# A change to a kernel

A Trainium2 kernel in raw Bass. Each change is traced through the code before it is run; then its result is given, and at the end why.

## The inputs

From the reference program:

~~~python
D_MODEL = 1024
BATCH = 1
SEQ = 512
DEPTH = 2
N_A_LAYERS = DEPTH // 2
N_B_LAYERS = DEPTH - N_A_LAYERS
SSM_GROUP = 16
SSM_GROUPS = D_MODEL // SSM_GROUP
SSM_STATE = 64
SSM_CHUNK = 128
DT_MIN = 1e-3
DT_MAX = 1e-1
HEAD_DIM = 64
N_HEADS = D_MODEL // HEAD_DIM
N_KV_HEADS = N_HEADS // 4
GQA_GROUP = N_HEADS // N_KV_HEADS
WINDOW = 128
ATTN_BLOCK = 128
ROPE_THETA = 500000.0
ROT_DIM = HEAD_DIM // 4
D_FF = 4 * D_MODEL
PLE_DIM = 256
RMS_EPS = 1e-6
NEG_INF = -1e30
RET_HEADS = 8
RET_DK = 64
RET_DV = 128
RET_CHUNK = 128
CONV_W = 1024
CONV_K = 3
MLA_HEADS = 8
MLA_NOPE = 128
MLA_ROPE = 64
MLA_DV = 128
Q_LORA = 384
KV_LORA = 256
ROPE_BASE = 10000.0
EPS = 1e-6
N_EVEN = (DEPTH + 1) // 2
N_ODD = DEPTH // 2
RET_QK = RET_HEADS * RET_DK
RET_V = RET_HEADS * RET_DV
EVEN_SPLITS = (RET_QK, RET_QK, RET_V, RET_V, CONV_W, CONV_W, CONV_W, CONV_W)
EVEN_IN = sum(EVEN_SPLITS)
EVEN_MIX = RET_V + CONV_W
MLA_QK = MLA_NOPE + MLA_ROPE
MLA_V = MLA_HEADS * MLA_DV
def setup_inputs(seed=0):
    out = dict(first_inputs(seed))
    for name, value in second_inputs(seed + 1).items():
        if name != "x":
            out[name + "_2"] = value
    return out
def setup_inputs(seed=0):
    import zlib
    import numpy as np
    out = dict(_drawn_inputs(seed))
    spreads = {}
    factors = {'norm_mix': 3.442,
     'ssm_lambda_re': 8.0,
     'kv_norm': 5.161,
     'attn_sinks': 3.323,
     'norm_ple': 8.0,
     'post_norm_2': 2.852,
     'even_conv_b_2': 8.0,
     'ret_gn_2': 5.016,
     'q_a_norm_2': 8.0,
     'kv_a_norm_2': 4.708}
    for name, (base, spread) in spreads.items():
        noise = np.random.default_rng([zlib.crc32(name.encode()), seed]).standard_normal(out[name].shape)
        drawn = base * np.exp(spread * noise) if base else spread * noise
        out[name] = __import__('jax').numpy.asarray(drawn.astype(out[name].dtype))
    for name, factor in factors.items():
        out[name] = (out[name] * factor).astype(out[name].dtype)
    return out
~~~

## The kernel

This version passes the check below. Parts that the changes do not touch are left out, as marked.

~~~python
from contextlib import ExitStack
import numpy as np
import concourse.bass as bass
from concourse import mybir
F32 = mybir.dt.float32
FR = mybir.dt.float32r
I32 = mybir.dt.int32
ALU = mybir.AluOpType
ACT = mybir.ActivationFunctionType
AX_X = mybir.AxisListType.X
P = 128
TOK = 512
D = 1024
KT = D // P
# ... lines 15 to 27 left out
HD, NKV, GQA, WIN = 64, 4, 4, 128
NB = TOK // P
# ... lines 30 to 33 left out
SLOTS = 4
# ... lines 35 to 45 left out
S0, SEG0, OUT0, NSTR, SEGS = {}, {}, {}, {}, {}
# ... lines 47 to 66 left out
GC = {}
# ... lines 68 to 70 left out
    GC[_name] = slice(_c, _c + _n)
    _c += _n
NGC = _c
# ... lines 74 to 79 left out
class Chain:
    def __init__(self, eng, sem):
        self.eng, self.sem, self.n, self.at = eng, sem, 0, None
    def now(self):
        return self.n if self.at is None else self.n + self.at[0] * self.at[1]
    def link(self, ins):
        ins.then_inc(self.sem, 1)
        self.n += 1
        self.eng.wait_ge(self.sem, self.now())
    def each(self, i, per):
        self.at, self.first = (i, per), self.n
    def done(self, count):
        assert self.n - self.first == self.at[1], (self.n - self.first, self.at[1])
        self.n, self.at = self.first + self.at[1] * count, None
def program(nc, a):
    with ExitStack() as top:
        def sem(name):
            return top.enter_context(nc.semaphore(name))
        def area(stack, name, shape, dt=F32):
            return stack.enter_context(nc.sbuf_tensor(name, shape, dt))
        ps = top.enter_context(nc.psum_tensor("ps", [P, 8, 512], F32))
        NRM, SX, SY, SZ = 4, 5, 6, 7
        raw = area(top, "raw", [P, RING, D])
        cst = area(top, "cst", [P, NCC])
        gp = area(top, "gp", [P, NGC])
# ... lines 105 to 141 left out
        with ExitStack() as p0:
            X = {"P": tuple(area(p0, "P" + part, [P, 2, TOK], FR) for part in "hl")}
# ... lines 144 to 152 left out
        cols = area(main, "cols", [P, 64])
        def pair(stack, name, tiles=KT):
            X[name] = (area(stack, name + "h", [P, tiles, TOK], FR), area(stack, name + "l", [P, tiles, TOK], FR))
        pair(main, "A")
        with ExitStack() as st:
            pair(st, "C")
            with ExitStack() as st2:
                pair(st2, "B")
                ple = area(st2, "ple", [P, KT, TOK])
            with ExitStack() as st2:
                yfm = area(st2, "yfm", [P, KT, ST, NC])
            with ExitStack() as st2:
                q1 = area(st2, "q1", [P, 8, TOK])
                k1 = area(st2, "k1", [P, 2, TOK + P])
                kv1 = area(st2, "kv1", [P, 4, TOK])
                v1 = area(st2, "v1", [P, NB, 256])
                rope1 = area(st2, "rope1", [P, 2, TOK])
# ... lines 170 to 175 stand in the diff
                v2 = area(st2, "v2", [P, NB, D])
                sgr = area(st2, "sgr", [P, KT, TOK])
                cu = area(st2, "cu", [P, TOK + 2])
                cy = area(st2, "cy", [P, TOK])
            with ExitStack() as st2:
                ybuf = area(st2, "ybuf", [P, KT, TOK])
# ... lines 182 to 188 stand in the diff
            qn = area(st, "qn", [P, MH, TOK])
            kn = area(st, "kn", [P, MH, TOK])
            qr = area(st, "qr", [P, 4, TOK])
            kr = area(st, "kr", [P, TOK])
            v3 = area(st, "v3", [P, NB, D])
            cm = area(st, "cm", [P, TOK])
            sm3 = area(st, "sm3", [P, SLOTS, TOK])
            with ExitStack() as st2:
                pair(st2, "L", 5)
            with ExitStack() as st2:
                sg3 = area(st2, "sg3", [P, KT, TOK])
# ... lines 200 to 217 left out
        rope_done = sem("rope_done")
# ... lines 219 to 228 left out
        c_ready = sem("c_ready")
        u_gain, turns, w_ready = sem("u_gain"), sem("turns"), sem("w_ready")
        e_ready, e_used, et_ps, et_sb, v_ps, v_sb, vp, d_ready, z_ready, zp, s_ready = (
            sem(n) for n in ("e_ready", "e_used", "et_ps", "et_sb", "v_ps", "v_sb", "vp", "d_ready", "z_ready", "zp", "s_ready"))
        k_out = sem("k_out")
        kst_ready, t_zero, g_ready, y_ps, yg_ready = (sem(n) for n in ("kst_ready", "t_zero", "g_ready", "y_ps", "yg_ready"))
# ... lines 235 to 240 stand in the diff
            return cst[:, CC[name]]
        def gain(name, m):
            return gp[:, GC[name].start + m:GC[name].start + m + 1]
# ... lines 244 to 249 stand in the diff
        p_raw = tab[:, M8 - 16:M8, :].rearrange("p (k a) c -> p k (a c)", k=2)
        squares = (sq, cy)
        def over(x, axis, n):
            x = x.unsqueeze(axis)
            shape = list(x.shape)
            shape[axis] = n
            return x.to_broadcast(shape)
        def by_group(x):
            return x.rearrange("p (g h) -> p g h", h=GH)
        def matrices(eng, ch, out, tr, pw, pi, first, x, z, gs, op):
            def pws(p):
                return over(p[:, first:first + ST, gs].rearrange("p r g -> p g r"), 3, GH)
            def mat(x):
                return over(x[:, gs, :], 2, ST)
# ... lines 264 to 270 left out
        def output_matrices(eng, ch, sl, scratch):
            gs = slice(sl * SG, (sl + 1) * SG)
            return matrices(eng, ch, out_place(sl).rearrange("p g n -> p (g n)"), scratch, pwr, pwi, 1, by_group(bC[:, 0, :]), by_group(bC[:, 1, :]), gs, ALU.subtract)
        finpre = cols[:, 0:KT]
# ... lines 275 to 277 left out
        def _(sp):
            sp.dma_start(lam[:, :, :], a["lam"]).then_inc(in_lam, 16)
            sp.dma_start(cst[:, :], a["cst"]).then_inc(in_cst, 16)
            sp.dma_start(gp[:, :], a["gp"]).then_inc(in_cst, 16)
# ... lines 282 to 354 left out
                nc.gpsimd.tensor_tensor(X["P"][1][:, k, :], p_raw[:, k, :], X["P"][0][:, k, :].bitcast(F32), ALU.subtract).then_inc(x_lo, 1)
# ... lines 356 to 361 left out
        def _(act):
# ... lines 363 to 366 left out
            def split_strip(t, seg, slot=None, turn=None):
# ... lines 368 to 372 left out
                nc.scalar.activation(whi[:, slot, :], raw[:, slot, :], ACT.Copy).then_inc(hi_ready, 1)
            def ahead(name, l):
                t = S0[name] + l + LEAD
                if t < NS:
                    split_strip(t, SEG0[name] + SEGS[name] * l)
# ... lines 378 to 385 left out
            def high(dst, m, src, scale=None):
                if scale is None:
                    nc.scalar.activation(X[dst][0][:, m, :], src, ACT.Copy).then_inc(x_hi, 1)
                else:
                    nc.scalar.activation(X[dst][0][:, m, :], src, ACT.Copy, scale=scale).then_inc(x_hi, 1)
                xs[0] += 1
            def root(n):
                nrm[0] += 1
                act.wait_ge(nrm_ps, nrm[0])
                nc.scalar.activation(std[:, :], ps[:, NRM, :], ACT.Sqrt, bias=eps, scale=1.0 / n).then_inc(nrm_std, 1)
# ... lines 396 to 402 left out
            nc.scalar.activation(tab[:, 8, :], tab[:, 7, :], ACT.Sin, bias=C("halfpi"), scale=-1.0).then_inc(tabs, 1)
# ... lines 404 to 410 left out
            def rotations(q):
# ... lines 412 to 415 left out
                nc.scalar.activation(Wc[:, gs, :], Wc[:, gs, :], ACT.Sin, bias=C("halfpi"), scale=-2 * PI_IN).then_inc(w_ready, 1)
# ... lines 417 to 419 left out
            nc.scalar.activation(ssum[:, 1, :], ssum[:, 0, :], ACT.Sqrt, bias=eps, scale=1.0 / D).then_inc(std_x, 1)
            for sl in range(NSL):
                if sl:
                    act.wait_ge(v_ps, sl)
                for half in range(2):
                    act.wait_ge(et_ps, 2 * sl + half + 1)
                    nc.scalar.copy(ET[:, 4 * half:4 * half + 4, :], ps[:, 2 + half, :].rearrange("p (g n) -> p g n", g=4)).then_inc(et_sb, 1)
                if sl in (NSL // 2, NSL - 1):
                    b = int(sl == NSL - 1)
                    act.wait_ge(e_used, NSL // 2 * (b + 1))
                    nc.scalar.copy(kst[:, b, :, :].rearrange("p h g -> p g h"), by_group(ps[:, b, :])).then_inc(k_out, 1)
# ... lines 431 to 433 left out
                nc.scalar.copy(vsb[:, :], ps[:, SX, :]).then_inc(v_sb, 1)
                nc.scalar.copy(dec[:, :, 1:NC], over(tab[:, M8, sl * SG:(sl + 1) * SG], 2, NC - 1)).then_inc(d_ready, 1)
# ... lines 436 to 461 left out
            for m in range(KT):
                act.wait_ge(in_y[[sl >= m for sl in LAST_BACK].index(True)], 16 * SG)
                nc.scalar.activation(X["A"][0][:, m, :].rearrange("p (c t) -> p c t", t=ST),
                                     yfm[:, m, :, :].rearrange("p t c -> p c t"), ACT.Copy).then_inc(x_hi, 1)
# ... lines 466 to 476 left out
            def mlp(layer):
                root(D)
                for kind, c in (("up", 0), ("up", 1), ("down", 0), ("up", 2), ("down", 1), ("up", 3), ("down", 2), ("down", 3)):
# ... lines 480 to 493 left out
                    else:
                        for m in range(KT):
                            ahead(name, m)
                            act.wait_ge(evac, OUT0[name] + m + 1)
                            high("B", m, h[:, m, :], gain(f"ple{layer}", m))
                            answer(nc.scalar.activation(sq[:, :], h[:, m, :], ACT.Square))
            def gate(layer):
                ahead(f"gate{layer}", 0)
                root(D)
                for m in range(KT):
                    act.wait_ge(evac, OUT0[f"gate{layer}"] + m + 1)
                    answer(nc.scalar.activation(sg[:, :], ev[:, 0, :], ACT.Sigmoid))
                    if m + 1 < KT:
                        ahead(f"gate{layer}", m + 1)
                    asked()
                    if layer == 0:
                        high("A", m, h[:, m, :], gain("kvn", m))
                        high("C", m, h[:, m, :], gain("mix1", m))
                    else:
                        high("C", m, h[:, m, :], finpre[:, m:m + 1])
                        nc.scalar.activation(cy[:, :], h[:, m, :], ACT.Square, scale=gain("fin", m))
# ... lines 515 to 520 left out
            act.dma_start(msk1[:, :, :], a["msk1"]).then_inc(in_a1, 16)
            root(D)
            for l in range(NSTR["kv"]):
                ahead("kv", l)
            for l in range(2):
                ahead("q", l)
            for j in range(2):
                act.wait_ge(vt_ps, j + 1)
                nc.scalar.copy(v1[:, :, j * P:(j + 1) * P], ps[:, NRM, :].rearrange("p (n d) -> p n d", n=NB)).then_inc(vt_done, 1)
# ... lines 530 to 555 stand in the diff
            for k in range(2):
                high("C", k, (sq, acc)[k][:, :])
            for m in range(KT):
                ahead("wo", m)
                act.wait_ge(evac, OUT0["wo"] + m + 1)
                high("B", m, h[:, m, :], gain("mlp1", m))
                answer(nc.scalar.activation(sq[:, :], h[:, m, :], ACT.Square))
            for l in range(2):
                ahead("proj1", l)
# ... lines 565 to 567 left out
            for l in range(2):
                ahead("even", l)
# ... lines 570 to 572 left out
            nc.scalar.activation(std[:, :], sq[:, :], ACT.Sqrt, bias=eps, scale=1.0 / D).then_inc(nrm_std, 1)
            for l in range(2, 8):
                ahead("even", l)
            def value(n, dst, m, bank=SZ):
                act.wait_ge(vt_ps, n + 1)
                nc.scalar.copy(dst[:, :, m * P:(m + 1) * P], ps[:, bank, :].rearrange("p (n d) -> p n d", n=NB)).then_inc(vt_done, 1)
            for m in range(8):
                ahead("even", 8 + m)
# ... lines 581 to 583 left out
            for m in range(8):
                ahead("even", 16 + m)
# ... lines 586 to 646 left out
            def exp3(un):
                n, q0 = (un % NB + 1) * P, 8 * (un % SLOTS)
                asked()
                answer(nc.scalar.activation(sm3[:, un % SLOTS, 0:n], sm3[:, un % SLOTS, 0:n], ACT.Exp, bias=cols[:, q0 + 1:q0 + 2],
                                            scale=MSCALE, accum_out=cols[:, q0 + 2:q0 + 3]))
# ... lines 652 to 656 left out
            for un in range(U3):
# ... lines 658 to 660 left out
                act.wait_ge(pt_ps, U1 + un + 1)
                nc.scalar.copy(ev[:, un % 2, 0:n], ps[:, 2 + un % 2, 0:n]).then_inc(pt_ready, 1)
# ... lines 663 to 675 left out
        def _(pe):
# ... lines 677 to 703 left out
                        last = nc.tensor.transpose(ps[:, 2 + half, g * P:(g + 1) * P], E[:, sl % 2, 4 * half + g, :], C("ident"))
# ... lines 705 to 755 left out
            def strip_part(name, l, part, x):
                slot = (S0[name] + l) % RING
                if part == 0:
                    pe.wait_ge(lo_ready, S0[name] + l + 1)
                    pe.wait_ge(evac, OUT0[name] + l)
                for k in (2 * part, 2 * part + 1):
                    last = product(slot, k, NRM, X[x][0][:, k, :], X[x][1][:, k, :], k == 0, k == KT - 1)
                if part == 3:
                    last.then_inc(seg_done, 1)
# ... lines 765 to 778 left out
            def norm(src=None, bank=NRM):
                nrm[0] += 1
                pe.wait_ge(ssq_ready, nrm[0])
                nc.tensor.matmul(ps[:, bank, :], C("ones"), acc[:, :] if src is None else src, start=True, stop=True).then_inc(nrm_ps, 1)
# ... lines 783 to 789 left out
            def partners(n, perm, src, bank):
                nc.tensor.matmul(ps[:, bank, :], C(perm), src, start=True, stop=True).then_inc(rope_ps, 1)
            def transposes(src, bank, n=NB):
                for k in range(n):
                    last = nc.tensor.transpose(ps[:, bank, k * P:(k + 1) * P], src[:, k * P:(k + 1) * P], C("ident"))
# ... lines 795 to 797 left out
            strips("glu", "A", XT["y"], n=16)
            mlp(0)
            strips("kv", "A", XT["kvq"], 2, n=NSTR["kv"], between=norm)
            strip("q", 0, 0, "C", XT["kvq"] + 1, 2)
            pe.wait_ge(evac, OUT0["q"] + 1)
            partners(0, "perm1", kv1[:, 0, :], SX)
            partners(1, "perm1", kv1[:, 1, :], SY)
            for j in range(2):
                if j:
                    pe.wait_ge(vt_done, j)
                transposes(kv1[:, 2 + j, :], NRM).then_inc(vt_ps, 1)
            partners(2, "perm1", q1[:, 0, :], SZ)
# ... lines 810 to 864 stand in the diff
            mlp(1)
            def even(l):
                strip("even", l, l, "C", XT["even"])
            for l in range(8):
                even(l)
                if l == 1:
                    norm()
                    norm(acc2, SX)
            for m in range(8):
                even(8 + m)
                if m >= 2:
                    pe.wait_ge(rope_done, 10 + m - 1)
                partners(10 + m, "perm2", (q2 if m < 4 else k2)[:, m % 4, :], SX + m % 2)
# ... lines 878 to 885 left out
            with pe.Fori(0, 8 // RING) as i:
                for j in range(RING):
                    strip("even", 16 + RING * i + j, 16 + j, "C", XT["even"])
            pe.wait_ge(rope_done, 18)
            pe.wait_ge(vt_done, 10)
            def ret_scores(jp):
# ... lines 892 to 894 left out
                transposes(k2[:, jp, :], SX).then_inc(rk_ps, 1)
                for b in range(2):
                    r = slice(64 * b, 64 * b + 64)
# ... lines 898 to 933 left out
            with pe.Fori(0, 2) as i:
                for j in range(8):
# ... lines 936 to 939 left out
                    x, xt = ("A", XT["conv"]) if j % 2 == 0 else ("C", XT["ret"])
# ... lines 941 to 946 left out
            for l in range(NSTR["odd"]):
                strip("odd", l, l, "A", XT["odd"], each=None if l else add_squares)
                if l == 1:
                    pe.wait_ge(evac, OUT0["odd"] + 1)
                    partners(18, "perm2", kr[:, :], SX)
                if l == 4:
                    norm()
            for l in range(NSTR["qb"]):
                short_strip("qb", l, 2, 3, "L", XT["lat"])
            norm()
            for l in range(NSTR["kvb"]):
                short_strip("kvb", l, 4, 2, "L", XT["lat"], 3)
                pe.wait_ge(evac, OUT0["kvb"])
                if l >= 2:
                    pe.wait_ge(rope_done, 18 + l)
                partners(19 + l, "perm2", qr[:, l, :], SX + l % 2)
            for m in range(8):
# ... lines 964 to 966 left out
                else:
                    pe.wait_ge(vt_done, 10)
                transposes(sm3[:, m % SLOTS, :], (SZ, NRM)[m % 2]).then_inc(vt_ps, 1)
            pe.wait_ge(evac, OUT0["mgate"])
            def scores3(un):
                hh, n = un // NB, un % NB
# ... lines 973 to 979 stand in the diff
            def values3(un):
                hh, n = un // NB, un % NB
                pe.wait_ge(pt_ready, U1 + un + 1)
                if n == 0 and hh >= 2:
                    pe.wait_ge(o_out, hh - 1)
                for kb in range(n + 1):
                    last = nc.tensor.matmul(ps[:, SX + hh % 2, n * P:(n + 1) * P], v3[:, kb, hh * P:(hh + 1) * P], ev[:, un % 2, kb * P:(kb + 1) * P],
                                            start=(kb == 0), stop=(kb == n))
                if n == NB - 1:
                    last.then_inc(o_ps, 1)
# ... lines 990 to 992 left out
            for un in range(U3):
                strip_part("mgate", un // 4, un % 4, "A")
                if un + 3 < U3:
                    scores3(un + 3)
                pe.wait_ge(p_ready, U1 + un + 1)
                if un >= 2:
                    pe.wait_ge(pt_ready, U1 + un - 1)
                transposes(sm3[:, un % SLOTS, :], 2 + un % 2, un % NB + 1).then_inc(pt_ps, 1)
# ... lines 1001 to 1003 left out
            strips("oout", "C", XT["oo"])
            norm()
        @block.vector
        def _(dve):
# ... lines 1008 to 1080 left out
            V.tensor_scalar(bC[:, 0, :], bC[:, 0, :], C("sgn"), None, ALU.mult).then_inc(c_ready, 1)
            def gc(x):
                return x.rearrange("p (g c) -> p g c", g=SG)
            def scan(sl):
# ... lines 1085 to 1092 left out
                V.tensor_tensor_scan(z2[:, :], dec[:, :, :].rearrange("p g c -> p (g c)"), z1[:, :], 0.0, ALU.mult, ALU.add).then_inc(z_ready, 1)
# ... lines 1094 to 1101 left out
            def inputs(sl):
# ... lines 1103 to 1108 left out
                matrices(V, ch, E[:, sl % 2, :, :].rearrange("p g n -> p (g n)"), bt[:, :], pEr, sEi, 0, b1, b2, gs, ALU.add).then_inc(e_ready, 1)
# ... lines 1110 to 1119 left out
            V.tensor_reduce(ssum[:, 0, :], ps[:, NRM, :].rearrange("p (g c) -> p c g", c=NC), AX_X, ALU.add).then_inc(ss_x, 1)
# ... lines 1121 to 1124 left out
            V.tensor_tensor(u[:, :, :], u[:, :, :], over(ssum[:, 2, :], 1, GR), ALU.mult).then_inc(u_ready, 1)
# ... lines 1126 to 1129 left out
            for sl in range(NSL):
                if sl in (NSL // 2, NSL - 1):
                    b = int(sl == NSL - 1)
                    dve.wait_ge(k_out, b + 1)
                    V.tensor_tensor(kst[0:GH, b, :, :], kst[0:GH, b, :, :], skip[:, b, :, :], ALU.add).then_inc(kst_ready, 1)
# ... lines 1135 to 1140 left out
            def ask(ins):
                ins.then_inc(to_act, 1)
                asks[0] += 1
            def answered():
                given[0] += 1
                dve.wait_ge(to_dve, given[0])
# ... lines 1147 to 1150 left out
            def low(dst, m, src, g=None):
                xs[0] += 1
                dve.wait_ge(x_hi, xs[0])
                hi, lo = X[dst][0][:, m, :].bitcast(F32), X[dst][1][:, m, :]
                if g is None:
                    V.tensor_tensor(lo, src, hi, ALU.subtract).then_inc(x_lo, 1)
                else:
                    V.scalar_tensor_tensor(lo, src, g, hi, ALU.mult, ALU.subtract).then_inc(x_lo, 1)
# ... lines 1159 to 1162 left out
            def add_square(last):
                dve.wait_ge(acc_add, adds[0])
                V.tensor_tensor(acc[:, :], acc[:, :], sq[:, :], ALU.add).then_inc(ssq_ready if last else acc_add, 1)
# ... lines 1166 to 1170 left out
            def scaled(name, o, dst, ends=1, at=None, by=None):
                out_ready(name, o, ends)
                V.tensor_tensor(dst, bank(name, o) if at is None else ps[:, at, :], (rstd if by is None else by)[:, :], ALU.mult).then_inc(evac, 1)
            def rotate(n, src, dst, part_bank, cos, sin, s1, s2):
# ... lines 1175 to 1177 left out
                V.tensor_tensor(dst, s1, s2, ALU.add).then_inc(rope_done, 1)
# ... lines 1179 to 1181 left out
            for m in range(4):
                out_ready("proj0", m)
                V.tensor_copy(ple[:, m, :], ps[:, NRM + m, :]).then_inc(evac, 1)
# ... lines 1185 to 1192 left out
            for m in range(KT):
# ... lines 1194 to 1198 left out
                V.tensor_tensor(X["A"][1][:, m, :].rearrange("p (c t) -> p c t", t=ST), yfm[:, m, :, :].rearrange("p t c -> p c t"),
                                X["A"][0][:, m, :].bitcast(F32).rearrange("p (c t) -> p c t", t=ST), ALU.subtract).then_inc(x_lo, 1)
# ... lines 1201 to 1217 left out
            def mlp(layer):
                root()
                for kind, c in (("up", 0), ("up", 1), ("down", 0), ("up", 2), ("down", 1), ("up", 3), ("down", 2), ("down", 3)):
# ... lines 1221 to 1231 left out
                    elif c < CHUNKS - 1:
                        with dve.Fori(0, 8 // RING) as i:
                            for j in range(RING):
                                o = RING * i + j
                                dve.wait_ge(seg_done, SEG0[name] + o + 1)
                                V.tensor_tensor(h[:, o, :], bank(name, j), h[:, o, :], ALU.add).then_inc(evac, 1)
                    else:
                        dve.wait_ge(evac, OUT0[name])
                        start_sum()
                        for m in range(KT):
                            out_ready(name, m)
                            V.tensor_tensor(h[:, m, :], bank(name, m), h[:, m, :], ALU.add).then_inc(evac, 1)
# ... lines 1244 to 1247 left out
            def gate(layer):
                name = f"gate{layer}"
                if layer == 1:
                    ch.link(V.tensor_tensor(finpre, gp[:, GC["fin"]], gp[:, GC["pre0"]], ALU.mult))
# ... lines 1252 to 1255 left out
                def finish(m):
                    if layer == 0:
                        low("A", m, h[:, m, :], gain("kvn", m))
                        low("C", m, h[:, m, :], gain("mix1", m))
                        answered()
                        add_square(m == KT - 1)
                    else:
                        low("C", m, h[:, m, :], finpre[:, m:m + 1])
                        answered()
                        add_square(m == KT - 1)
                        last = V.tensor_tensor(acc2, acc2, cy[:, :], ALU.add)
# ... lines 1267 to 1270 left out
                for m in range(KT + 1):
                    if m < KT:
                        scaled(name, m, ev[:, 0, :])
                    if m:
                        finish(m - 1)
                    if m < KT:
                        answered()
                        ch.link(V.tensor_tensor(ev[:, 1, :], sg[:, :], ple[:, m, :], ALU.mult))
                        ask(V.tensor_tensor(h[:, m, :], h[:, m, :], ev[:, 1, :], ALU.add))
                        dve.wait_ge(to_act, asks[0])
            mlp(0)
            gate(0)
# ... lines 1283 to 1288 stand in the diff
            dve.wait_ge(evac, OUT0["q"] + 1)
            dve.wait_ge(in_a1, 32)
            rc, rs = rope1[:, 0, :], rope1[:, 1, :]
            for j in range(2):
                rotate(j, kv1[:, j, :], k1[:, j, P:], ps[:, SX + j, :], rc, rs, ev[:, 0, :], ev[:, 1, :])
# ... lines 1294 to 1334 stand in the diff
                low("C", k, (sq, acc)[k][:, :])
            dve.wait_ge(x_lo, xs[0])
            start_sum()
            for m in range(KT):
                out_ready("wo", m)
                V.tensor_tensor(h[:, m, :], bank("wo", m), h[:, m, :], ALU.add).then_inc(evac, 1)
                dve.wait_ge(evac, OUT0["wo"] + m + 1)
                low("B", m, h[:, m, :], gain("mlp1", m))
                answered()
# ... lines 1344 to 1352 left out
            ch.link(V.tensor_tensor(sq[:, :], ps[:, SX, :], rstd[:, :], ALU.mult))
            V.tensor_copy(sgr[:, KT - 1, :], rstd[:, :])
            ask(V.tensor_tensor(sq[:, :], sq[:, :], rstd[:, :], ALU.mult))
            dve.wait_ge(nrm_std, nrm[0])
            ch.link(V.reciprocal(sq[:, :], std[:, :]))
            ch.link(V.tensor_tensor(rstd[:, :], rstd[:, :], sq[:, :], ALU.mult))
            for o in range(8):
                scaled("even", o, (q2 if o < 4 else k2)[:, o % 4, :])
            for m in range(KT):
                last = V.scalar_tensor_tensor(h[:, m, :], h[:, m, :], gain("fin", m), sgr[:, KT - 1, :], ALU.mult, ALU.mult)
            ch.link(last)
            V.memset(cu[:, 0:2], 0.0)
            for m in range(8):
# ... lines 1366 to 1372 left out
                dve.wait_ge(rope_done, 10 + m + 1)
# ... lines 1374 to 1384 left out
            def masked_scores(jp, b):
# ... lines 1386 to 1388 left out
                V.tensor_tensor(by_chunk(ev[:, 1, :]), by_chunk(ps[:, (SZ, SY)[b], :]), over(rmask[:, hh, :], 1, NB), ALU.mult).then_inc(rs_sb, 1)
# ... lines 1390 to 1409 left out
            def head_out(jp, b):
# ... lines 1411 to 1415 left out
                V.scalar_tensor_tensor(sgr[:, hh, :], std[:, :], gain("gn", hh), sgr[:, hh, :], ALU.mult, ALU.mult).then_inc(r_out, 1)
# ... lines 1417 to 1471 left out
            scaled("odd", 0, kr[:, :])
            start_sum()
            for m in range(5):
                scaled("odd", 1 + m, kn[:, m, :])
                answered()
                add_square(m in (2, 4))
                low("L", m, kn[:, m, :], gain("qa", m) if m < 3 else gain("kva", m - 3))
                if m == 1:
                    rotate(18, kr[:, :], kr[:, :], ps[:, SX, :], rcos[:, :], rsin[:, :], ev[:, 0, :], ev[:, 1, :])
# ... lines 1481 to 1483 left out
            dve.wait_ge(rope_done, 19)
            root(sg)
            for o in range(12):
                scaled("qb", o, qn[:, o, :] if o < 8 else qr[:, o - 8, :], by=sg)
            root(sq)
            dve.wait_ge(x_lo, xs[0])
            for l in range(NSTR["kvb"]):
                for q in range(4):
                    o = 4 * l + q
                    if o < 8:
                        scaled("kvb", o, kn[:, o, :], by=sq)
                    else:
                        if o >= 8 + SLOTS:
                            dve.wait_ge(vt_ps, 10 + o - 8 - SLOTS + 1)
                        scaled("kvb", o, sm3[:, o % SLOTS, :], by=sq)
                rotate(19 + l, qr[:, l, :], qr[:, l, :], ps[:, SX + l % 2, :], rcos[:, :], rsin[:, :], ev[:, 0, :], ev[:, 1, :])
                dve.wait_ge(rope_done, 20 + l)
            dve.wait_ge(evac, OUT0["mgate"])
            dve.wait_ge(vt_ps, 18)
# ... lines 1503 to 1511 stand in the diff
                n, q0 = (un % NB + 1) * P, 8 * (un % SLOTS)
                answered()
                ch.link(V.reciprocal(cols[:, q0 + 3:q0 + 4], cols[:, q0 + 2:q0 + 3]))
                V.tensor_scalar(sm3[:, un % SLOTS, 0:n], sm3[:, un % SLOTS, 0:n], cols[:, q0 + 3:q0 + 4], None, ALU.mult).then_inc(p_ready, 1)
            def gated(hh):
                dve.wait_ge(o_ps, KT + hh + 1)
                dve.wait_ge(silu_done, 8 + hh + 1)
                V.tensor_tensor(sg[:, :], ps[:, SX + hh % 2, :], sg3[:, hh, :], ALU.mult).then_inc(o_out, 1)
            masked_max3(0)
            masked_max3(1)
            for un in range(U3):
                if un + 2 < U3:
                    if un + 2 >= SLOTS:
                        dve.wait_ge(pt_ps, U1 + un + 3 - SLOTS)
# ... lines 1526 to 1529 left out
                if un % NB == 2 and un > NB:
                    low("C", un // NB - 1, sg[:, :])
                if un % NB == NB - 1:
                    scaled("mgate", un // NB, sg3[:, un // NB, :], at=NRM)
            gated(MH - 1)
            dve.wait_ge(o_out, MH)
            low("C", MH - 1, sg[:, :])
# ... lines 1537 to 1539 left out
def constants():
    f = np.float32
    cst = np.zeros((P, NCC), f)
    cst[:, CC["ident"]] = np.eye(P)
# ... lines 1544 to 1565 left out
    rmask = np.where(rel[:, None, :] >= 0, np.exp(lg[None, :, None] * np.maximum(rel, 0)[:, None, :]), 0.0) * RDK ** -0.5
# ... lines 1567 to 1588 left out
def layouts(v):
# ... lines 1590 to 1617 left out
    def cols(x):
# ... lines 1619 to 1652 left out
~~~

## The check

Each version is built for the chip and then run in the instruction-level simulator with its race detector on. The run must end, and the outputs must be finite and agree with the reference within bounds. A version can fail by a data race, a semaphore race, a deadlock, NaN or inf, wrong values, a read of memory that it has not written, or a refusal by the build. The simulator fills memory that was never written with NaN and refuses most reads of bytes that still belong to an earlier tile. The race detector takes semaphore waits and drains, with what follows from them, as order. Queue order serves between TensorE's matmuls and transposes, except in the row-tile case below; on another engine it does not order a compute instruction's write after an earlier compute instruction's read, whatever the distance. It also counts as data races, when nothing orders them, two engines on one PSUM bank and 32-partition quadrant, reads included; two matmuls from different row tiles of one tiling mode into one bank and quadrant; and two Pool instructions in which different Q7 cores both read or both write the same 16 partitions, the cores being counted from each operand's start partition. A wait on an engine's compute instruction covers its earlier compute instructions. Most reads of SBUF or PSUM bytes last written under another tensor's name are refused, padding included.

## Change 1, to the kernel above

~~~diff
--- before.py
+++ after.py
@@ -170,6 +170,7 @@
                 msk1 = area(st2, "msk1", [P, 3, 256])
                 sm1 = area(st2, "sm1", [P, SLOTS, 2, 256])
                 pt1 = area(st2, "pt1", [P, 2, 512])
+                nsink = area(st2, "nsink", [P, 16])
             with ExitStack() as st2:
                 q2 = area(st2, "q2", [P, 4, TOK])
                 k2 = area(st2, "k2", [P, 4, TOK])
@@ -182,7 +183,7 @@
         with ExitStack() as st2:
             for k in ("C",):
                 area(st2, "pad_c", [P, 2 * KT * TOK])
-            area(st2, "pad_b", [P, 3 * KT * TOK + SLOTS * TOK // 2 + 8])
+            area(st2, "pad_b", [P, 3 * KT * TOK + SLOTS * TOK // 2 + 24])
             rmask = area(st2, "rmask", [P, RH, P])
             xi = area(st2, "xi", [P, 4, P])
         with ExitStack() as st:
@@ -235,6 +236,7 @@
         toep = [sem("toep0"), sem("toep1")]
         y_out = [sem("y_out0"), sem("y_out1")]
         sc_ps, sc_out, p_ready, pt_ps, pt_ready, o_ps, o_out = (sem(n) for n in ("sc_ps", "sc_out", "p_ready", "pt_ps", "pt_ready", "o_ps", "o_out"))
+        rc_ready = sem("rc_ready")
         rk_ps, rs_ps, rk_sb, rs_sb, rkv_ps, rpv, r_ps, r_out = (
             sem(n) for n in ("rk_ps", "rs_ps", "rk_sb", "rs_sb", "rkv_ps", "rpv", "r_ps", "r_out"))
         def C(name):
@@ -244,6 +246,7 @@
         eps = C("eps")
         M8 = 20
         U1 = 8 * 2 * 2
+        PAIRS = U1 // 2
         U3 = MH * NB
         MSCALE = float(MN + MR) ** -0.5
         LAT_K = {"qb": 3, "kvb": 2}
@@ -530,26 +533,36 @@
             act.dma_start(sq[:, :], a["p"][1, :, 0, :]).then_inc(in_p, 16)
             act.dma_start(acc[:, :], a["p"][1, :, 1, :]).then_inc(in_p, 16)
             def exp1(un):
-                b, q0 = un // 2 % 2, 16 * (un % SLOTS)
-                sink = gain("sink", un // 4 * 2 + b)
+                q0 = 16 * (un % SLOTS)
+                sink = gain("sink", un // 4 * 2 + un % 2)
                 asked()
                 for n in range(2):
                     nc.scalar.activation(sm1[:, un % SLOTS, n, :], sm1[:, un % SLOTS, n, :], ACT.Exp, bias=cols[:, q0 + 4 + n:q0 + 5 + n],
                                          scale=float(HD) ** -0.5, accum_out=cols[:, q0 + 6 + n:q0 + 7 + n])
                 answer(nc.scalar.activation(cols[:, q0 + 8:q0 + 10], cols[:, q0 + 4:q0 + 6], ACT.Exp, bias=sink))
+            def norm1(un):
+                q0 = 16 * (un % SLOTS)
+                for n in range(2):
+                    last = nc.scalar.activation(sm1[:, un % SLOTS, n, :], sm1[:, un % SLOTS, n, :], ACT.Copy, scale=cols[:, q0 + 12 + n:q0 + 13 + n])
+                last.then_inc(p_ready, 1)
             exp1(0)
             exp1(1)
-            for un in range(U1):
-                if un + 2 < U1:
-                    exp1(un + 2)
-                act.wait_ge(pt_ps, un + 1)
-                nc.scalar.copy(pt1[:, un % 2, :], ps[:, 2 + un % 2, :]).then_inc(pt_ready, 1)
-                if un % 4 == 1 and un > 4:
-                    m = un // 4 - 1
-                    act.wait_ge(o_ps, m + 1)
-                    high("A", m, ps[:, SX + m % 2, :])
-                if un % 4 == 2 and un // 4 + 2 < NSTR["q"]:
-                    ahead("q", un // 4 + 2)
+            for pair in range(PAIRS):
+                m = pair // 2
+                act.wait_ge(rc_ready, pair + 1)
+                for un in (2 * pair, 2 * pair + 1):
+                    norm1(un)
+                if pair + 1 < PAIRS:
+                    exp1(2 * pair + 2)
+                    exp1(2 * pair + 3)
+                for un in (2 * pair, 2 * pair + 1):
+                    act.wait_ge(pt_ps, un + 1)
+                    nc.scalar.copy(pt1[:, un % 2, :], ps[:, 2 + un % 2, :]).then_inc(pt_ready, 1)
+                if pair % 2 == 1 and m:
+                    act.wait_ge(o_ps, m)
+                    high("A", m - 1, ps[:, SX + (m - 1) % 2, :])
+                if pair % 2 == 1 and m + 2 < NSTR["q"]:
+                    ahead("q", m + 2)
             act.wait_ge(o_ps, KT)
             high("A", KT - 1, ps[:, SX + (KT - 1) % 2, :])
             act.wait_ge(in_p, 48)
@@ -810,55 +823,60 @@
             pe.wait_ge(vt_done, 2)
             for part in range(4):
                 strip_part("q", 1, part, "C")
-            def scores1(un):
-                m, b, r = un // 4, un // 2 % 2, slice(64 * (un // 2 % 2), 64 * (un // 2 % 2) + 64)
+            def scores1(pair):
+                m = pair // 2
                 pe.wait_ge(rope_done, 3 + m)
-                if un >= 2:
-                    pe.wait_ge(sc_out, un - 1)
+                if pair:
+                    pe.wait_ge(sc_out, pair)
                 for k in range(2):
-                    n = un % 2 * 2 + k
-                    last = nc.tensor.matmul(ps[:, un % 2, k * 256:(k + 1) * 256], q1[r, m, n * P:(n + 1) * P],
-                                            k1[r, m // 4, n * P:(n + 2) * P], start=True, stop=True)
+                    n = pair % 2 * 2 + k
+                    for b in range(2):
+                        r = slice(64 * b, 64 * b + 64)
+                        last = nc.tensor.matmul(ps[:, b, k * 256:(k + 1) * 256], q1[r, m, n * P:(n + 1) * P],
+                                                k1[r, m // 4, n * P:(n + 2) * P], start=True, stop=True)
                 last.then_inc(sc_ps, 1)
-            def values1(un):
-                m, b = un // 4, un // 2 % 2
-                r = slice(64 * b, 64 * b + 64)
-                pe.wait_ge(pt_ready, un + 1)
-                if un == 0:
+            def values1(pair):
+                m = pair // 2
+                pe.wait_ge(pt_ready, 2 * pair + 2)
+                if pair == 0:
                     pe.wait_ge(vt_done, 2)
-                if un % 4 == 0 and m >= 2:
+                if pair % 2 == 0 and m >= 2:
                     pe.wait_ge(x_lo, XT["o"] + m - 1)
                 for k in range(2):
-                    n = un % 2 * 2 + k
+                    n = pair % 2 * 2 + k
                     for kb in range(2):
                         if n + kb == 0:
                             continue
-                        v = v1[:, n + kb - 1, m // 4 * P + 64 * b:m // 4 * P + 64 * b + 64]
-                        last = nc.tensor.matmul(ps[r, SX + m % 2, n * P:(n + 1) * P], v, pt1[:, un % 2, (2 * k + kb) * P:(2 * k + kb + 1) * P],
-                                                start=(kb == 0 or n == 0), stop=(kb == 1))
-                if un % 4 == 3:
+                        for b in range(2):
+                            v = v1[:, n + kb - 1, m // 4 * P + 64 * b:m // 4 * P + 64 * b + 64]
+                            last = nc.tensor.matmul(ps[64 * b:64 * b + 64, SX + m % 2, n * P:(n + 1) * P], v,
+                                                    pt1[:, b, (2 * k + kb) * P:(2 * k + kb + 1) * P], start=(kb == 0 or n == 0), stop=(kb == 1))
+                if pair % 2 == 1:
                     last.then_inc(o_ps, 1)
-            for un in range(3):
-                scores1(un)
-            for un in range(U1):
-                m = un // 4
-                if m + 2 < KT:
-                    strip_part("q", m + 2, un % 4, "C")
-                if un % 4 == 0 and m + 1 < KT:
+            scores1(0)
+            scores1(1)
+            for pair in range(PAIRS):
+                m = pair // 2
+                if pair % 2 == 0 and m + 1 < KT:
                     pe.wait_ge(rope_done, 3 + m)
                     pe.wait_ge(evac, OUT0["q"] + m + 2)
                     partners(3 + m, "perm1", q1[:, m + 1, :], SZ)
-                if un + 3 < U1:
-                    scores1(un + 3)
-                pe.wait_ge(p_ready, un + 1)
-                if un >= 2:
-                    pe.wait_ge(pt_ready, un - 1)
-                for k in range(4):
-                    last = nc.tensor.transpose(ps[:, 2 + un % 2, k * P:(k + 1) * P], sm1[:, un % SLOTS, k // 2, k % 2 * P:(k % 2 + 1) * P], C("ident"))
-                last.then_inc(pt_ps, 1)
-                if un:
-                    values1(un - 1)
-            values1(U1 - 1)
+                if m + 2 < KT:
+                    strip_part("q", m + 2, 2 * (pair % 2), "C")
+                if pair:
+                    values1(pair - 1)
+                for un in (2 * pair, 2 * pair + 1):
+                    pe.wait_ge(p_ready, un + 1)
+                    if un >= 2:
+                        pe.wait_ge(pt_ready, un - 1)
+                    for k in range(4):
+                        last = nc.tensor.transpose(ps[:, 2 + un % 2, k * P:(k + 1) * P], sm1[:, un % SLOTS, k // 2, k % 2 * P:(k % 2 + 1) * P], C("ident"))
+                    last.then_inc(pt_ps, 1)
+                if m + 2 < KT:
+                    strip_part("q", m + 2, 2 * (pair % 2) + 1, "C")
+                if pair + 2 < PAIRS:
+                    scores1(pair + 2)
+            values1(PAIRS - 1)
             strips("wo", "A", XT["o"])
             for l in range(2):
                 short_strip("proj1", l, 4, 2, "C", XT["p1"])
@@ -973,7 +991,7 @@
                 r = slice(64 * (hh % 2), 64 * (hh % 2) + 64)
                 pe.wait_ge(rope_done, 19 + hh // 2 + 1)
                 if un >= 2:
-                    pe.wait_ge(sc_out, U1 + un - 1)
+                    pe.wait_ge(sc_out, PAIRS + un - 1)
                 keys, qs = (n + 1) * P, slice(n * P, (n + 1) * P)
                 nc.tensor.matmul(ps[:, un % 2, 0:keys], qn[:, hh, qs], kn[:, hh, 0:keys], start=True, stop=False)
                 nc.tensor.matmul(ps[:, un % 2, 0:keys], qr[r, hh // 2, qs], kr[r, 0:keys], start=False, stop=True).then_inc(sc_ps, 1)
@@ -1283,6 +1301,7 @@
             root()
             dve.wait_ge(seg_done, SEG0["kv"])
             V.memset(k1[:, :, 0:P], 0.0)
+            V.tensor_scalar(nsink[:, :], gp[:, GC["sink"]], -1.0, None, ALU.mult)
             for o in range(4):
                 scaled("kv", o, kv1[:, o, :])
             scaled("q", 0, q1[:, 0, :])
@@ -1294,41 +1313,45 @@
                 dve.wait_ge(rope_done, j + 1)
             def rotate_q(m):
                 rotate(2 + m, q1[:, m, :], q1[:, m, :], ps[:, SZ, :], rc, rs, ev[:, 0, :], ev[:, 1, :])
-            def masked_max(un):
+            def masked(pair):
+                s0 = 2 * pair % SLOTS
+                msk = msk1[:, 0:2, :] if pair % 2 == 0 else msk1[:, 1:3, :]
+                dve.wait_ge(sc_ps, pair + 1)
+                V.tensor_tensor(sm1[:, s0:s0 + 2, :, :], ps[:, 0:2, :].rearrange("p b (n k) -> p b n k", n=2), over(msk, 1, 2), ALU.add).then_inc(sc_out, 1)
+                dve.wait_ge(sc_out, pair + 1)
+            def maxima(un):
                 q0 = 16 * (un % SLOTS)
-                mx, mm, ng = cols[:, q0:q0 + 2], cols[:, q0 + 2:q0 + 4], cols[:, q0 + 4:q0 + 6]
-                msk = msk1[:, 0:2, :] if un % 2 == 0 else msk1[:, 1:3, :]
-                dve.wait_ge(sc_ps, un + 1)
-                V.tensor_tensor(sm1[:, un % SLOTS, :, :], ps[:, un % 2, :].rearrange("p (n k) -> p n k", n=2), msk, ALU.add).then_inc(sc_out, 1)
-                dve.wait_ge(sc_out, un + 1)
-                ch.link(V.tensor_reduce(mx, sm1[:, un % SLOTS, :, :], AX_X, ALU.max))
-                ch.link(V.tensor_scalar(mm, mx, float(HD) ** -0.5, gain("sink", un // 4 * 2 + un // 2 % 2), ALU.mult, ALU.max))
-                ask(V.tensor_scalar(ng, mm, -1.0, None, ALU.mult))
-            def normed(un):
-                q0 = 16 * (un % SLOTS)
-                rsum, es, dn, rc_ = (cols[:, q0 + k:q0 + k + 2] for k in (6, 8, 10, 12))
+                sink = un // 4 * 2 + un % 2
+                ch.link(V.tensor_reduce(cols[:, q0:q0 + 2], sm1[:, un % SLOTS, :, :], AX_X, ALU.max))
+                ask(V.tensor_scalar(cols[:, q0 + 4:q0 + 6], cols[:, q0:q0 + 2], -float(HD) ** -0.5, nsink[:, sink:sink + 1], ALU.mult, ALU.min))
+            def reciprocals(pair):
+                s0 = 2 * pair % SLOTS
+                at = cols[:, 16 * s0:16 * (s0 + 2)].rearrange("p (s k) -> p s k", s=2)
                 answered()
-                ch.link(V.tensor_tensor(dn, rsum, es, ALU.add))
-                ch.link(V.reciprocal(rc_, dn))
-                V.tensor_scalar(sm1[:, un % SLOTS, 0, :], sm1[:, un % SLOTS, 0, :], rc_[:, 0:1], None, ALU.mult)
-                V.tensor_scalar(sm1[:, un % SLOTS, 1, :], sm1[:, un % SLOTS, 1, :], rc_[:, 1:2], None, ALU.mult).then_inc(p_ready, 1)
+                answered()
+                ch.link(V.tensor_tensor(at[:, :, 10:12], at[:, :, 6:8], at[:, :, 8:10], ALU.add))
+                V.reciprocal(at[:, :, 12:14], at[:, :, 10:12]).then_inc(rc_ready, 1)
             rotate_q(0)
             scaled("q", 1, q1[:, 1, :], at=NRM)
-            masked_max(0)
-            masked_max(1)
-            for un in range(U1):
-                if un % 4 == 1 and un // 4 + 1 < KT:
-                    dve.wait_ge(rope_done, 3 + un // 4)
-                    rotate_q(un // 4 + 1)
-                if un + 2 < U1:
-                    if un + 2 >= SLOTS:
-                        dve.wait_ge(pt_ps, un + 3 - SLOTS)
-                    masked_max(un + 2)
-                normed(un)
-                if un % 4 == 2 and un > 4:
-                    low("A", un // 4 - 1, ps[:, SX + (un // 4 - 1) % 2, :])
-                if un % 4 == 3 and un // 4 + 2 < KT:
-                    scaled("q", un // 4 + 2, q1[:, un // 4 + 2, :], at=NRM)
+            masked(0)
+            maxima(0)
+            maxima(1)
+            for pair in range(PAIRS):
+                m = pair // 2
+                reciprocals(pair)
+                if pair + 1 < PAIRS:
+                    if pair:
+                        dve.wait_ge(pt_ps, 2 * pair)
+                    masked(pair + 1)
+                    maxima(2 * pair + 2)
+                    maxima(2 * pair + 3)
+                if pair % 2 == 0 and m + 1 < KT:
+                    dve.wait_ge(rope_done, 3 + m)
+                    rotate_q(m + 1)
+                if pair % 2 == 1 and m:
+                    low("A", m - 1, ps[:, SX + (m - 1) % 2, :])
+                if pair % 2 == 1 and m + 2 < KT:
+                    scaled("q", m + 2, q1[:, m + 2, :], at=NRM)
             low("A", KT - 1, ps[:, SX + (KT - 1) % 2, :])
             dve.wait_ge(in_p, 48)
             for k in range(2):
@@ -1503,9 +1526,9 @@
             dve.wait_ge(in_cm, 16)
             def masked_max3(un):
                 n, q0 = (un % NB + 1) * P, 8 * (un % SLOTS)
-                dve.wait_ge(sc_ps, U1 + un + 1)
+                dve.wait_ge(sc_ps, PAIRS + un + 1)
                 V.tensor_tensor(sm3[:, un % SLOTS, 0:n], ps[:, un % 2, 0:n], cm[:, TOK - n:TOK], ALU.add).then_inc(sc_out, 1)
-                dve.wait_ge(sc_out, U1 + un + 1)
+                dve.wait_ge(sc_out, PAIRS + un + 1)
                 ch.link(V.tensor_reduce(cols[:, q0:q0 + 1], sm3[:, un % SLOTS, 0:n], AX_X, ALU.max))
                 ask(V.tensor_scalar(cols[:, q0 + 1:q0 + 2], cols[:, q0:q0 + 1], -MSCALE, None, ALU.mult))
             def normed3(un):
~~~

### Trace

1. Hunks in order.
 - Areas: `nsink` [P,16] F32 is added after `pt1`; `pad_b` grows from `+ 8` to `+ 24` words.
 - Names: semaphore `rc_ready`; `PAIRS = 16`.
 - ScalarE: `exp1` takes its head from `un % 2`; `norm1` is new and increments `p_ready`; the loop runs over pairs.
 - TensorE: `scores1(pair)` writes banks 0 and 1 with one `sc_ps` per pair; `values1(pair)` uses both `pt1` slots; strip parts move.
 - `scores3`: `sc_out` base becomes PAIRS.
 - VectorE: `nsink` is written; `masked`, `maxima`, `reciprocals` replace `masked_max`, `normed`.
 - `masked_max3`: `sc_ps` and `sc_out` bases become PAIRS.

2. Space. The growth is 64 bytes per partition in one stack. `pad_b` grows by the same 16 words, so `rmask` and `xi` keep their place past `nsink`. The other areas of the pad formula are not all printed; the equal growth keeps the relation.

3. Semaphore totals. `sc_ps` and `sc_out` now reach 16 in layer 1, matching the base PAIRS in `scores3` and `masked_max3`. `p_ready` gets one per unit from `norm1`: 32, so `pe.wait_ge(p_ready, U1 + un + 1)` stays right. `pt_ps` and `pt_ready` stay 32. `o_ps` rises on odd pairs: 8 = KT. `p_ready` changes producer, ScalarE in layer 1 and VectorE later. VectorE's first later increment follows many waits on ScalarE and TensorE work, and every `norm1` precedes transposes that PE awaited, so the order holds. `scores3(0)` and `scores3(1)` skip the `sc_out` wait as before; that distant write follows the layer's completed VectorE reads.

4. Unit meaning. Pair p has m = p//2, blocks n = p%2*2 + k; unit 2p+b is head half b. Sink index `un // 4 * 2 + un % 2` gives, for un=5, head 3: m=1, b=1. Correct. In `masked`, `ps[:, 0:2, :]` as `p b (n k)` is [128,2,2,256]; `s0 = 2*pair%4` is 0 or 2, and `sm1[:, s0:s0+2]` is [128,2,2,256]. The mask [P,2,256] is unsqueezed at 1 to [P,2,2,256]. Four dims fit the 4-D operand, one PSUM input only, fp32. Mask by pair parity: even holds blocks 0,1, as the old `un % 2 == 0`.

5. Row tiles. Does `scores1` break the rule about different row tiles on one bank? b=0 uses rows 0-63 into bank 0; b=1 uses rows 64-127 into bank 1. Each bank sees one row tile always within attention: bank 0 gets only b=0. Formerly b changed in one bank, held apart by `sc_out`. Pair p+1 rewrites both banks after `sc_out >= p`... for `pair` the wait is `sc_out >= pair`, meaning masked(pair-1) has read. Good. The single `last.then_inc` is on b=1, k=1; the Trainium skill says on the tensor engine that matmuls complete in program order, so it covers bank 0.

6. `values1`: column tiles. b=0 writes partitions 0-63, b=1 writes 64-127 of one bank, both with full 128-row contraction, so the row tile is the same. Groups: for n≥1, start at kb=0, stop at kb=1, interleaved between b; quadrants differ, so the `first_mm` clear of one does not reach the other. Within one half, n follows n. Sound. `pt1[:, b, ...]` is unit 2p+b, slot un%2 = b. Columns (2k+kb)·128 match the transposes of `sm1[..., k//2, k%2*P...]`.

7. `pt1` reuse. ScalarE copies unit 2p+2 into `pt1[:,0]` after `pt_ps >= 2p+3`. PE order in pair p+1: `values1(p)` precedes the transposes of 2p+2, so that increment covers the values reads. Closed. Banks 2,3: transposes of un wait `pt_ready >= un-1`, i.e. unit un-2 copied. Also closed.

8. `sm1` slots. `masked(pair+1)` writes slots of units 2(pair-1), and 2(pair-1)+1, transposed in pair-1: `pt_ps >= 2*pair` is that count. For pair=0, `masked(1)` writes slots 2,3, fresh. `cols` slots: maxima(2p+2) overwrite q0..q0+5 of units 2p-2, read by exp1 (answered by reciprocals(p-1)); columns 12-13 are read by `norm1`, rewritten by reciprocals(p+1) after exp1(2p+2..3), which ScalarE queues after norm1(p); the `answered` wait covers them. exp1 writes columns 6-9 read by reciprocals(p-1) on VectorE; the ask for it follows those on VectorE. `dn` columns 10-11 are same-engine and linked by ch; the reciprocal's read of 10-11 in pair p-1 is before a write in pair p+1: ScalarE waited `rc_ready` p, and answers later pass. Closed.

9. `maxima`: ch.link waits the reduce. Ask's write q0+4..5. Algebra: min(-s·mx, -sink) = -max(s·mx, sink). ScalarE bias uses it; `exp(ng + sink)` remains. Right. `nsink` is written by `V.tensor_scalar` without an increment; is its later read ordered? It is a scalar pointer in maxima(0). Between them come `scaled` with `evac` increments and `dve.wait_ge(evac, OUT0["q"] + 1)`; that increment comes from a later instruction than `nsink`'s on VectorE, and a wait on an engine's compute instruction covers its earlier compute instructions. `gp` sink columns: 16 by the index range; `in_cst` was awaited long before by VectorE users of `gain`. Stale bytes at `nsink`: first-written by the tensor_scalar under its own name, after `seg_done` SEG0["kv"]; earlier occupants of the bytes were last accessed where? It lies after `pt1` at about 4096+1024+2048+1024+1024+768+2048+1024 = 13056 words; B plus ple span 8192+4096 = 12288, so past both, yet the larger early areas in lines left out are finished before layer 0's MLP.

10. `norm1`. ScalarE writes `sm1` in place after `rc_ready >= pair+1`. Reads of `sm1` written by exp1 on the same ScalarE: exp1's answer was awaited by VectorE before `rc_ready`, so closed. `scale=cols` pointer with Copy: `high` already uses Copy with an AP scale (`gain`). Two norm1 activations per unit, the last one increments; covers the first. `reciprocals` writes `at[:, :, 12:14]`, a 3-D view, both slots: 16·(s0+2) ≤ 64. Good.

11. asked/answered balance: each unit asks once; exp1 asked once and answers once; reciprocals answered twice. exp1(0), exp1(1) precede the loop and use asks of maxima(0), (1). `asked` text is left out; the counts stay 32 each.

12. Deadlock walk. PE: scores1(0), scores1(1) needs `sc_out` 1. Pair 0: partners(3) after `rope_done` 3 and evac q+2 (VectorE's `scaled("q",1)`, before the loop). strip_part q2 part 0 waits evac OUT0+2: available. Transposes 0: `p_ready` 1 from norm1(0) after `rc_ready` 1. VectorE pair 0: reciprocals, masked(1) needs scores1(1): issued before. rotate_q(1) needs partners. Then scores1(2) waits `sc_out` 2. Pair 1: partners skipped; strip part 2; values1(0) waits `pt_ready` 2; VectorE pair 1: reciprocals(1), pt_ps 2, masked(2) needs scores1(2), issued at end of PE pair 0. But scores1(2) has m=1, waiting `rope_done >= 4`, from rotate_q(1) in VectorE pair 0. Fine. Generally scores1(p+2) at even p waits rotate_q(m+1), done in VectorE pair p after masked(p+1), which precedes. scaled("q",m+2) in pair 2m+1 needs part 3, issued after transposes 4m+2, 4m+3, needing `norm1`. Good. Next partners waits evac OUT0+m+2, for m=1: 3, from VectorE pair 1. Good.

13. High/low and banks. ScalarE in odd pair, m≥1: `o_ps >= m`, from values1(2m-1) issued in PE pair 2m, before that pair's transposes. Fine. `values1(2m)` writing SX+m%2 waits `x_lo >= XT+m-1`, i.e. low of m-2, done in VectorE pair 2(m-2)+3 = 2m-1; it runs in PE pair 2m+1. Does low wait high only? `low` waits `x_hi`; that follows `o_ps`. Bank collision: high and low read SX+(m-1)%2, ordered; while PE writes the other. partners(0), (1) on SX, SY were read by rotate(0), (1) before `rope_done`. SZ: partners(3+m) waits `rope_done` 3+m. Closed.
 NRM: next strip's part 0 waits evac of the last. Closed.

14. `ahead("q", m+2)` at ScalarE odd pairs for m+2 < NSTR["q"]=8: m = 1..5 under the test `pair % 2 == 1`; and m=0 at pair 1. Old: un%4==2 gave m=0..5. Same set, later position: after pair 2m+1's copies. Strip q m+2's own splitting was done LEAD earlier; does the later place starve? ahead(l) splits strip l+LEAD; PE reaches that strip LEAD trips on. ahead q,2 is now after copies of pair 1, which need transposes of pair 1, preceded by strip_part q2 parts 0..2 only. ahead may wait `seg_done` of strip q 2+LEAD-RING (left out); whether it needs the strip already issued depends on LEAD and RING. Part 3 of q2 follows those transposes without any ScalarE dependence, and old code also called it before strip part 3 completion could be assured, so `seg_done` comes.

15. Race check on q1 and rotate scratch: ev is used by scaled/rotate only here; rotate's tensor text is left out, and `rope_done` is awaited before the next. `rotate_q(m+1)` writes q1[m+1] read by partners(3+m), which completed by `rope_ps`. Its last rotate (m=7) is followed by no local `rope_done` wait in this loop, but scores1(14) waits `rope_done` 10. Rotations 6 trips apart on `ev` have `rope_done` waits `3+m`.

16. Forecast. No step ends in a fault. The riskiest new access is `norm1` and the paired `pt1` reads; `act.wait_ge(rc_ready, pair + 1)` and the order of `values1(pair - 1)` before the transposes that raise `pt_ps` close them. The version should pass; the unseen lines of `split_strip`, which `ahead` calls, and byte layout are the remaining risk.

Verdict before the run: it passes the check (chance of passing: 77 in 100).

### Result

The version passed the check. It also gave the right result on a Trainium2 chip.

## Why change 1 passed

A near version read memory that it had not written, or went out of bounds:

~~~text
RuntimeError: Attempt to read data for sbuf tensor rmask (id: 81) accessed memory that's potentially conflicting with
  - nsink (line 99, 
~~~

From that version to this one:

~~~diff
--- before.py
+++ after.py
@@ -184,5 +184,5 @@
             for k in ("C",):
                 area(st2, "pad_c", [P, 2 * KT * TOK])
-            area(st2, "pad_b", [P, 3 * KT * TOK + SLOTS * TOK // 2 + 8])
+            area(st2, "pad_b", [P, 3 * KT * TOK + SLOTS * TOK // 2 + 24])
             rmask = area(st2, "rmask", [P, RH, P])
             xi = area(st2, "xi", [P, 4, P])
~~~

The easiest break is the stack layout. `rmask` is placed after `pad_c` and `pad_b`, which stand in for the earlier `C` pair and the areas opened after it. `pad_c` is 2·8·512 = 8192 words, the same as the `C` pair.

The attention areas then take q1 4096, k1 1280, kv1 2048, v1 1024, rope1 1024, msk1 768, sm1 2048 and pt1 1024, 13312 words in all. The new `nsink` fills words 13312 to 13327.

With `+ 8`, `pad_b` is 12288 + 1024 + 8 = 13320 words, so `rmask` would start inside `nsink` and share 8 words with it. With `+ 24` it is 13336, so `rmask` starts 8 words past the end of `nsink`. That line keeps the version right.

The near version differs only in that line, and its message names exactly this pair: a read of `rmask` conflicting with `nsink`. The deciding rule comes from the check: most reads of bytes last written under another tensor's name are refused. `V.tensor_scalar(nsink[:, :], ...)` writes those bytes. Why the simulator saw that write as the later one rests on the load of `rmask`, which is left out; likely it is issued early.

The trace in hindsight. Step 2 decided it: the pad grows by the same 16 words as `nsink`. It did not prove the old margin, and the last step ranked other accesses as riskiest.

False steps:
- Step 2, "not all printed": every area from q1 to nsink is printed; they sum to 13328 words.
- Step 8, "rewritten by reciprocals(p+1)": slots alternate, so reciprocals(p+2) rewrites them. "q0..q0+5": `maxima` writes columns 0, 1, 4 and 5.
- Step 9, "= 13056": k1 is 2·640 = 1280, giving 13312.
- Step 15, "Rotations 6 trips apart": `rotate_q` runs on even pairs, two trips apart. "`ev` is used by scaled/rotate" (written there without quotes): in this phase `scaled` writes `kv1` and `q1`, so of the two only `rotate` takes `ev`.

Step 14 rested on the left-out lines of `split_strip`, which `ahead` calls, and step 15 on `rotate`. The pass settles both doubts, and the byte layout, for this version.

To carry over. When a change adds an area to a stacked scope, sum that scope in words and compare it with any padding area that keeps a later tensor clear of it, since a pad with 8 spare words does not cover a 16-word addition.
